# A change to a kernel

A Trainium2 kernel in raw Bass. Each change is traced through the code before it is run; then its result is given, and at the end why.

## The inputs

From the reference program:

~~~python
D_MODEL = 2048
BATCH = 1
SEQ = 1024
DEPTH = 1
DEC_BATCH = 8
DEC_SEQ = 8
PAST_LEN = 1024
PAGE_SIZE = 128
HEAD_DIM = 128
DIL_PAIRS = ((128, 1), (512, 4), (2048, 16))
N_GROUPS_A = len(DIL_PAIRS)
HEADS_PER_GROUP_A = 4
N_QH_A = N_GROUPS_A * HEADS_PER_GROUP_A
N_KVH_A = HEADS_PER_GROUP_A
WIDTH_A = HEADS_PER_GROUP_A * HEAD_DIM
WINDOW_MAX = 2048
N_QH_B = 8
N_KVH_B = 2
WIDTH_B = N_QH_B * HEAD_DIM
N_IDX_HEADS = 4
IDX_DIM = 64
TOPK_MAX = 256
BLOCK = 128
ROPE_THETA = 10000.0
EPS = 1e-6
SPLIT_SIZES = (N_QH_A * HEAD_DIM, N_KVH_A * HEAD_DIM, N_KVH_A * HEAD_DIM, WIDTH_A,
               N_QH_B * HEAD_DIM, N_KVH_B * HEAD_DIM, N_KVH_B * HEAD_DIM, WIDTH_B,
               N_IDX_HEADS * IDX_DIM, IDX_DIM, N_IDX_HEADS, D_MODEL, D_MODEL)
D_IN = sum(SPLIT_SIZES)
kernel_name = 'hybrid_dilated_dsa_gated_decode_step'
_drawn_inputs = setup_inputs
def setup_inputs(seed: int = 0) -> dict:
    key = jax.random.key(seed)
    ks = jax.random.split(key, 20)
    n_pages = PAST_LEN // PAGE_SIZE
    n_pool = (5 * DEC_BATCH * n_pages + 3) // 4
    win_buf = min(WINDOW_MAX, PAST_LEN)
    def nrm(k, shape, s=1.0):
        return s * jax.random.normal(k, shape, jnp.float32)
    page_table = jax.random.permutation(ks[7], n_pool)[: DEC_BATCH * n_pages].reshape(DEC_BATCH, n_pages).astype(jnp.int32)
    return {
        'x_prompt': nrm(ks[0], (BATCH, SEQ, D_MODEL)),
        'x_sample': nrm(ks[1], (DEC_BATCH, DEC_SEQ, D_MODEL)),
        'cache_win_k': nrm(ks[2], (DEPTH, DEC_BATCH, win_buf, N_KVH_A, HEAD_DIM)),
        'cache_win_v': nrm(ks[3], (DEPTH, DEC_BATCH, win_buf, N_KVH_A, HEAD_DIM)),
        'cache_k': nrm(ks[4], (DEPTH, n_pool, PAGE_SIZE, N_KVH_B, HEAD_DIM)),
        'cache_v': nrm(ks[5], (DEPTH, n_pool, PAGE_SIZE, N_KVH_B, HEAD_DIM)),
        'cache_idx_k': nrm(ks[6], (DEPTH, n_pool, PAGE_SIZE, IDX_DIM)),
        'page_table': page_table,
        'c_prompt': nrm(ks[8], (BATCH, D_MODEL)),
        'c_sample': nrm(ks[9], (DEC_BATCH, D_MODEL)),
        'g_norm': 1.0 + nrm(ks[10], (DEPTH, D_MODEL), 0.02),
        'w_ada': nrm(ks[11], (DEPTH, D_MODEL, 3 * D_MODEL), D_MODEL ** -0.5),
        'b_ada': nrm(ks[12], (DEPTH, 3 * D_MODEL), 0.02),
        'w_in': nrm(ks[13], (DEPTH, D_MODEL, D_IN), D_MODEL ** -0.5),
        'w_pa': nrm(ks[14], (DEPTH, WIDTH_A, D_MODEL), WIDTH_A ** -0.5),
        'w_pb': nrm(ks[15], (DEPTH, WIDTH_B, D_MODEL), WIDTH_B ** -0.5),
        'w_out': nrm(ks[16], (DEPTH, D_MODEL, D_MODEL), D_MODEL ** -0.5),
        'g_final': 1.0 + nrm(ks[17], (D_MODEL,), 0.02),
    }
def setup_inputs(seed=0):
    import zlib
    import numpy as np
    out = dict(_drawn_inputs(seed))
    spreads = {}
    factors = {'g_norm': 3.166, 'g_final': 2.826}
    for name, (base, spread) in spreads.items():
        noise = np.random.default_rng([zlib.crc32(name.encode()), seed]).standard_normal(out[name].shape)
        drawn = base * np.exp(spread * noise) if base else spread * noise
        out[name] = __import__('jax').numpy.asarray(drawn.astype(out[name].dtype))
    for name, factor in factors.items():
        out[name] = (out[name] * factor).astype(out[name].dtype)
    return out
~~~

## The kernel

This version passes the check below. Parts that the changes do not touch are left out, as marked.

~~~python
from contextlib import ExitStack
import numpy as np
import concourse.bass as bass
from concourse import mybir
F32 = mybir.dt.float32
F32R = mybir.dt.float32r
BF16 = mybir.dt.bfloat16
I32 = mybir.dt.int32
ALU = mybir.AluOpType
ACT = mybir.ActivationFunctionType
AX = mybir.AxisListType.X
P = 128
D = 2048
KT = D // P
SEQ = 1024
NB, NT = 8, 8
SMP = NB * NT
TOK = SEQ + SMP
QT = SEQ // P
TT = QT + 1
PAST = 1024
PAGES = PAST // P
POOL_PAGES = 80
HD = 128
HA, HB, KVB, GRP = 4, 8, 2, 3
IH, ID = 4, 64
TOPK = 256
EPS = 1e-6
SCALE = HD ** -0.5
# ... lines 30 to 37 left out
T_QA, T_KA, T_VA, T_ZA = N_IDX, N_IDX + 12, N_IDX + 16, N_IDX + 20
T_QB, T_KB, T_VB, T_ZB = N_IDX + 24, N_IDX + 32, N_IDX + 34, N_IDX + 36
T_G = N_IDX + N_MAIN
# ... lines 41 to 46 stand in the diff
        half = dim // 2
        inv = np.exp(np.arange(half, dtype=np.float32) * np.float32(-np.log(10000.0) / half)).astype(np.float32)
        ang = (pos[None, :] * inv[:, None]).astype(np.float32)
# ... lines 50 to 53 left out
    t["rot"] = np.stack([*rot(HD), *rot(ID)]).astype(np.float32)
# ... lines 55 to 62 left out
    rows = np.arange(96)
# ... lines 64 to 88 left out
def need(eng, sem, value):
    if not (isinstance(value, int) and value <= 0):
        eng.wait_ge(sem, value)
def decode_step(nc, ins, outs, scr):
    ctx = ExitStack()
    with ctx:
        base = (nc.sbuf_base + 63) // 64 * 64
        def at(name, shape, dt, off):
            return nc.alloc_sbuf_tensor_at(name, shape, dt, offset=base + off)
        def sem(name):
            return ctx.enter_context(nc.semaphore(name))
        banks = ctx.enter_context(nc.psum_tensor("banks", [P, 8, 512], F32))
        ident = at("ident", [P, P], F32, 0)
        identb = at("identb", [P, P], BF16, 512)
        mod_t = at("mod_t", [P, 48, 9], F32, 768)
        gmod = at("gmod", [P, KT, 9], F32, 2496)
        bada_t = at("bada_t", [P, 48], F32, 3072)
        gn_t = at("gn_t", [P, KT], F32, 3264)
# ... lines 107 to 118 stand in the diff
        gn_r = at("gn_r", [KT, P], F32, H_HI + 49664)
        W0 = H_LO + KT * TOK * 4
        w_hi = at("w_hi", [P, 2, KT, P], F32R, W0)
        w_lo = at("w_lo", [P, 2, KT, P], F32R, W0 + 16384)
        w_raw = at("w_raw", [P, KT, P], F32, W0 + 32768)
        rot_cos = at("rot_cos", [P, TOK], F32, W0 + 40960)
        rot_sin = at("rot_sin", [P, TOK], F32, W0 + 45312)
        col = at("col", [P, 2, TOK], F32, W0 + 49664)
# ... lines 127 to 130 left out
        pages_i = at("pages_i", [P, PAGES, NB, ID], F32, W0)
# ... lines 132 to 135 left out
        qi_pair = at("qi_pair", [P, IH, NB // 2, SMP], F32, W0 + 50176)
        relu_s = at("relu_s", [P, 2, TOK], F32, W0 + 54272)
        wi_r = at("wi_r", [IH, TOK], F32, W0 + 62976)
        wi_tok = at("wi_tok", [P, TT, IH], F32, W0 + 67328)
        diag = at("diag", [P, P], F32, W0 + 67488)
        mask_i = at("mask_i", [SMP, SMP], F32, W0 + 68000)
        acc = at("acc", [P, 2, TOK], F32, W0)
        pages_n = at("pages_n", [1, NB * PAGES], I32, 4064)
# ... lines 144 to 149 stand in the diff
        c_turned = sem("c_turned")
        c_copied = sem("c_copied")
        x_landed = [sem(f"x_landed{i}") for i in range(2)]
        x_ssum = sem("x_ssum")
        x_root = sem("x_root")
        x_rstd = sem("x_rstd")
        x_scaled = sem("x_scaled")
# ... lines 157 to 163 stand in the diff
        hs_mul = sem("hs_mul")
        hs_set = sem("hs_set")
        hi_set = sem("hi_set")
        lo_set = sem("lo_set")
        w_landed = sem("w_landed")
        w_hi_set = sem("w_hi_set")
        w_lo_set = sem("w_lo_set")
        chunk_done = sem("chunk_done")
        chunk_free = sem("chunk_free")
# ... lines 173 to 178 stand in the diff
        idx_copied = sem("idx_copied")
        idx_pair_set = sem("idx_pair_set")
        score_done = sem("score_done")
# ... lines 182 to 190 left out
        x_tiles = [(ins["x_prompt"][0, t * P:(t + 1) * P, :], P) for t in range(QT)]
        x_tiles.append((ins["x_sample"].rearrange("b t d -> (b t) d"), SMP))
        w_in = ins["w_in"][0]
        w_ada = ins["w_ada"][0]
        def load_tile(sp, t, src, width=P):
            need(sp, w_lo_set, t)
            sp.dma_start(w_raw[:, :, 0:width], src.rearrange("(k p) n -> p k n", p=P)).then_inc(w_landed, 16)
        def split_hi(act, t, par, width=P):
            act.wait_ge(w_landed, 16 * (t + 1))
            need(act, chunk_done, 3 * (t - 1))
            nc.scalar.copy(w_hi[:, par, :, 0:width], w_raw[:, :, 0:width]).then_inc(w_hi_set, 1)
        def split_lo(dve, t, par, width=P):
            dve.wait_ge(w_hi_set, t + 1)
            nc.vector.tensor_tensor(w_lo[:, par, :, 0:width], w_raw[:, :, 0:width], w_hi[:, par, :, 0:width],
                                    ALU.subtract).then_inc(w_lo_set, 1)
        def products(pe, t, par, width=P):
            pe.wait_ge(w_lo_set, t + 1)
            for c, (a, b) in enumerate(CHUNKS):
                need(pe, chunk_free, 3 * t + c - 2)
                for k in range(KT):
# ... lines 211 to 213 left out
                    mm = nc.tensor.matmul(dst, w_lo[:, par, k, 0:width], h_hi[:, k, a:b], start=False,
                                          stop=(k == KT - 1))
                mm.then_inc(chunk_done, 1)
# ... lines 217 to 222 left out
        def leave_rotated(dve, t, par, earlier, rotated, half, rows=P, plain=0, between=None):
            need(dve, col_stored[par], 16 * earlier)
            for c, (a, b) in enumerate(CHUNKS):
# ... lines 226 to 238 left out
                nc.vector.tensor_tensor(col[0:rows, par, a:b], rot_a[0:rows, s, 0:n], rot_b[0:rows, s, 0:n],
                                        ALU.add).then_inc(rot_set, 1)
                if between:
                    between(dve)
        IDX_SRC = [(w_in[:, COL_QI:COL_QI + P], P), (w_in[:, COL_QI + P:COL_QI + 2 * P], P),
                   (w_in[:, COL_KI:COL_KI + ID + IH], ID + IH)]
        RUNS = [(T_QA, 4, "rot", True), (T_QA + 8, 4, "rot", True), (T_VA, 2, ACT.Copy, False),
                (T_ZA, 2, ACT.Silu, False), (T_QB, 5, "rot", False), (T_VB, 1, ACT.Copy, False),
                (T_ZB, 4, ACT.Silu, True), *[(T_G + 8 * n, 4, ACT.Sigmoid, True) for n in range(4)]]
        ROUNDS = TOPK // 8 // 8
# ... lines 249 to 254 stand in the diff
        v_tok = at("v_tok", [P, TT, VW], F32, A0 + 26112)
        q_tile = at("q_tile", [P, 2, GRP * HA + HB, P], F32, A0 + 53760)
        p_buf = at("p_buf", [P, 2, 15 * P], F32, A0 + 74240)
        p_t = at("p_t", [P, 2, SEQ], F32, A0 + 89600)
# ... lines 259 to 261 left out
        keep_f = at("keep_f", [P, SEQ], F32, A0 + 126208)
# ... lines 263 to 305 left out
        T_BANK, O_BANK = 6, 7
# ... lines 307 to 348 left out
        def act_attention(act):
# ... lines 350 to 366 left out
            for n in range(NJ + 4):
                if n < NJ:
                    act.wait_ge(nmx_set, n + 1)
                    need(act, t_done, 0 if n < 2 else last_use(n - 2) + 1)
                    nc.scalar.activation(p_buf[:, n % 2, 0:width_of(n)], flat(s_bank(n), P, width_of(n)), ACT.Exp,
                                         bias=nmx[:, n:n + 1], scale=SCALE, accum_out=lsum[:, n:n + 1])\
# ... lines 373 to 447 left out
        def pe_attention(pe):
# ... lines 449 to 472 left out
            def scores(n):
# ... lines 474 to 487 left out
                for lhs, kh, key0, width, mask in strips:
                    for a, b in pieces(at_col, width):
# ... lines 490 to 492 left out
                        if mask is not None:
                            mm = nc.tensor.matmul(dst, identb[:], mask[:, a - at_col:b - at_col], start=False, stop=True)
                        else:
                            mm = nc.tensor.matmul(dst[:, width - P:width], identb[:], mask_b[:, 14 * P:15 * P],
# ... lines 497 to 653 left out
        def act_sample(act):
            def keys_out(base):
                for j in range(1, KU, 2):
                    h, half = key_group(j)
# ... lines 658 to 661 left out
            def body(b, par, half, last):
                act.wait_ge(nma_set, b + 1)
                if not isinstance(b, int) or b >= 1:
                    act.wait_ge(so_done, b)
                nc.scalar.activation(pa_s[:], flat(0, 96, NK), ACT.Exp, bias=row_s[0:96, NMA:NMA + 1], scale=SCALE,
                                     accum_out=row_s[0:96, LA:LA + 1]).then_inc(ea_done, 1)
                act.wait_ge(nmb_set, b + 1)
                nc.scalar.activation(pb_s[:], flat(3, SMP, NK), ACT.Exp, bias=row_s[0:SMP, NMB:NMB + 1], scale=SCALE,
                                     accum_out=row_s[0:SMP, LB:LB + 1]).then_inc(eb_done, 1)
                base = b * SU + KU
                if not last:
                    keys_out(base)
                else:
                    base = base - KU
                act.wait_ge(st_done, base + KU + 3)
                nc.scalar.copy(pb_t[:, 0:PAGES, :], banks[:, 6, :].rearrange("p (c r) -> p c r", c=PAGES))\
                    .then_inc(st_out[0], 1)
                act.wait_ge(st_done, base + KU + 4)
                nc.scalar.copy(pb_t[0:SMP, PAGES, :], banks[0:SMP, 7, 0:SMP]).then_inc(st_out[1], 1)
            each_sequence(act, body)
            act_merge(act)
        def dve_sample(dve):
            def keys_out(base):
                for j in range(0, KU, 2):
                    h, half = key_group(j)
# ... lines 687 to 691 left out
            def body(b, par, half, last):
                col1 = lambda c, r0=0, r1=96: row_s[r0:r1, c:c + 1]
                def link(ins_, sem_, per, k):
                    ins_.then_inc(sem_, 1)
                    dve.wait_ge(sem_, b * per + k)
                dve.wait_ge(sa_done, b + 1)
                link(nc.vector.tensor_reduce(col1(MXA), flat(0, 96, NK), AX, ALU.max), sa_step, 3, 1)
                for g in range(GRP):
                    last_i = nc.vector.tensor_copy(row_s[0:32, MX3 + g:MX3 + g + 1], col1(MXA, 32 * g, 32 * g + 32))
                link(last_i, sa_step, 3, 2)
                link(nc.vector.tensor_reduce(row_s[0:32, MXC:MXC + 1], row_s[0:32, MX3:MX3 + GRP], AX, ALU.max),
                     sa_step, 3, 3)
                for g in range(GRP):
                    last_i = nc.vector.tensor_scalar(col1(NMA, 32 * g, 32 * g + 32), row_s[0:32, MXC:MXC + 1], -SCALE,
                                                     None, ALU.mult)
                last_i.then_inc(nma_set, 1)
                dve.wait_ge(sb_done, b + 1)
                link(nc.vector.tensor_reduce(col1(MXB, 0, SMP), flat(3, SMP, NK), AX, ALU.max), sb_step, 1, 1)
                nc.vector.tensor_scalar(col1(NMB, 0, SMP), col1(MXB, 0, SMP), -SCALE, None, ALU.mult)\
                    .then_inc(nmb_set, 1)
                base = b * SU + KU
                if not last:
                    keys_out(base)
                else:
                    base = base - KU
                dve.wait_ge(la_sum, b + 1)
                nc.vector.reciprocal(col1(RA), banks[0:96, 2, 256:257]).then_inc(ra_set, 1)
                dve.wait_ge(ra_set, b + 1)
                nc.vector.tensor_scalar(pa_s[:], pa_s[:], col1(RA), None, ALU.mult).then_inc(pa_set, 1)
                dve.wait_ge(eb_done, b + 1)
                nc.vector.reciprocal(col1(RB, 0, SMP), col1(LB, 0, SMP)).then_inc(rb_set, 1)
                dve.wait_ge(rb_set, b + 1)
                nc.vector.tensor_scalar(pb_s[:], pb_s[:], col1(RB, 0, SMP), None, ALU.mult).then_inc(pb_set, 1)
                by_group = lambda rows, bank, a, c: banks[0:rows, bank, a:a + 96 * c].rearrange(
                    "p (c g r) -> p c r g", c=c, g=GRP)
                dve.wait_ge(st_done, base + KU + 1)
                nc.vector.tensor_reduce(pa_t[:, 0:5, :], by_group(P, 6, 0, 5), AX, ALU.add).then_inc(st_out[0], 1)
                dve.wait_ge(st_done, base + KU + 2)
                nc.vector.tensor_reduce(pa_t[:, 5:8, :], by_group(P, 7, 0, 3), AX, ALU.add)
                nc.vector.tensor_reduce(pa_t[0:SMP, 8:9, :], by_group(SMP, 7, 288, 1), AX, ALU.add)\
                    .then_inc(st_out[1], 1)
                dve.wait_ge(so_done, b + 1)
                nc.vector.tensor_copy(o_s[:, :, bass.ds(b * NT, NT)],
                                      banks[:, 2, 128:224].rearrange("p (m n) -> p m n", n=NT)).then_inc(so_out, 1)
            each_sequence(dve, body)
            dve_merge(dve)
        def pe_sample(pe):
            def turn_keys(base, earlier, par):
                for j in range(KU):
                    h, half = key_group(j)
                    if not isinstance(earlier, int) or earlier + j // 2 > 0:
                        pe.wait_ge(st_out[j % 2], earlier + j // 2)
                    src = win_k[:, par] if h < HA else pool_k[:, par]
# ... lines 745 to 755 left out
            def body(b, par, half, last):
# ... lines 757 to 763 left out
                for a, z, bank in strips():
# ... lines 765 to 769 left out
                    mm = nc.tensor.matmul(dst, identb[0:96, 0:96], mask, start=False, stop=True)
                mm.then_inc(sa_done, 1)
                for a, z, bank in strips():
# ... lines 773 to 777 left out
                    mm = nc.tensor.matmul(banks[0:SMP, 3 + bank, 0:z - a], rep_own[:, par, :], keep_sb[:, a:z],
# ... lines 779 to 814 left out
                for kv in range(KVB):
                    dst = banks[:, 2, 160 + kv * 32:160 + (kv + 1) * 32]
                    c0 = (HA + kv) * HD
                    for c in range(PAGES + 1):
                        v = pool_v[:, par, c, kv * HD:(kv + 1) * HD] if c < PAGES else v_tok[0:SMP, QT, c0:c0 + HD]
                        w = pb_t[0:P if c < PAGES else SMP, c, kv * 32:(kv + 1) * 32]
                        mm = nc.tensor.matmul(dst, v, w, start=(c == 0), stop=(c == PAGES))
# ... lines 822 to 834 left out
        merged = at("merged", [P, 2, TOK], F32, W0 + 58368)
# ... lines 836 to 853 left out
        m_set = sem("m_set")
# ... lines 855 to 881 left out
        w_pa, w_pb, w_out = ins["w_pa"][0], ins["w_pb"][0], ins["w_out"][0]
        y_tiles = [(outs["y_prompt"][0, t * P:(t + 1) * P, :], P) for t in range(QT)]
        y_tiles.append((outs["y_sample"].rearrange("b t d -> (b t) d"), SMP))
        def sp_merge(sp):
            sp.wait_ge(o_s_stored, 16)
            for k in range(KO):
                need(sp, og_set, k - 1)
                z = T_ZA + k if k < KA else T_ZB + k - KA
# ... lines 890 to 900 stand in the diff
            column_tiles(sp, load_merge)
            sp.wait_ge(u_done, 3 * KT)
            sp.wait_ge(m_set, 3 * KT)
# ... lines 904 to 906 left out
            for k in range(KT):
                need(sp, m_lo_set, k - 1)
                sp.dma_start(m_in[:, k % 2, :], scr["merged"][k]).then_inc(m_landed[k % 2], 16)
# ... lines 910 to 914 left out
            sp.dma_start(g_row[:], ins["g_final"].rearrange("(o n) -> o n", o=1).to_broadcast([P, D])).then_inc(g_landed, 16)
            for i in range(2):
                sp.wait_ge(r_stored[i], 32 * (KT // 2))
            for t in range(TT):
                rows = ROWS_OF(t)
                need(sp, y_sum, t - 1)
                sp.dma_start(r_row[0:rows, t % 2, :], scr["resid"][t * P:t * P + rows, :]).then_inc(row_landed[t % 2], 16)
                sp.dma_start(x_row[0:rows, t % 2, :], x_tiles[t][0]).then_inc(row_landed[t % 2], 16)
        def pool_merge(pool):
            def store_merged(c, par, half):
                pool.wait_ge(m_set, 3 * c + 3)
                pool.dma_start(scr["merged"][bass.ds(c, 1)][0], merged[:, par, :]).then_inc(m_stored[par], 16)
            column_tiles(pool, store_merged)
            def store_resid(c, par, half):
                pool.wait_ge(r_copied, 3 * c + 3)
                cols = bass.ds(c * P, P)
                pool.dma_start(scr["resid"][0:SEQ, cols].rearrange("(t p) n -> p t n", p=P), r_tok[:, par, 0:QT, :])\
                    .then_inc(r_stored[par], 16)
                pool.dma_start(scr["resid"][SEQ:TOK, cols], r_tok[0:SMP, par, QT, :]).then_inc(r_stored[par], 16)
# ... lines 934 to 938 left out
            pool.wait_ge(y_stored[0], 16 * ((TT + 1) // 2))
            pool.wait_ge(y_stored[1], 16 * (TT // 2))
            pool.wait_ge(kv_stored, 16 * 10)
        def act_merge(act):
            for k in range(KO):
                act.wait_ge(og_set, k + 1)
                nc.scalar.copy(o_hi[:, k, :], og[:, k % 2, :]).then_inc(o_hi_set, 1)
            def split_merge(c, par, half):
                act.wait_ge(u_landed, 32 * c + 32)
                need(act, u_done, (c - 1) * 3)
                nc.scalar.copy(w_hi[:, par, 0:KO, :], w_raw[:, 0:KO, :]).then_inc(u_hi_set, 1)
            column_tiles(act, split_merge)
            for k in range(KT):
                act.wait_ge(m_landed[k % 2], 16 * (k // 2 + 1))
                nc.scalar.copy(h_hi[:, k, :], m_in[:, k % 2, :]).then_inc(m_hi_set, 1)
# ... lines 954 to 977 left out
            for t in range(TT):
                rows = ROWS_OF(t)
                act.wait_ge(y_sum, t + 1)
                nc.scalar.activation(y_sq[0:rows, :], y_row[0:rows, t % 2, :], ACT.Square,
                                     accum_out=ssum[0:rows, t:t + 1]).then_inc(y_ssum, 1)
                act.wait_ge(y_ssum, t + 1)
                nc.scalar.activation(rstd[0:rows, t:t + 1], ssum[0:rows, t:t + 1], ACT.Sqrt, bias=epst[0:rows, :],
                                     scale=1.0 / D).then_inc(y_root, 1)
# ... lines 986 to 1077 left out
        def pe_merge(pe):
            def three_passes(dst, par, ks, a, b, hi, lo):
                for k in ks:
                    nc.tensor.matmul(dst, w_hi[:, par, k, :], hi[:, k, a:b], start=(k == ks[0]), stop=False)
                    nc.tensor.matmul(dst, w_hi[:, par, k, :], lo[:, k, a:b], start=False, stop=False)
                    mm = nc.tensor.matmul(dst, w_lo[:, par, k, :], hi[:, k, a:b], start=False, stop=(k == ks[-1]))
# ... lines 1084 to 1128 left out
        def index_scores(dve):
# ... lines 1130 to 1138 left out
            for h in range(IH):
                src = qi_t[ID * (h % 2):ID * (h % 2) + ID, h // 2, SEQ:TOK].rearrange(
# ... lines 1141 to 1152 left out
            for j, t in enumerate(PICKS):
# ... lines 1154 to 1158 left out
                for h in range(IH):
# ... lines 1160 to 1164 left out
                    else:
                        nc.vector.scalar_tensor_tensor(out=out, in0=relu_s[0:rows, n % 2, 0:width],
                                                       scalar=wi_tok[0:rows, t, h:h + 1], in1=out, op0=ALU.mult,
                                                       op1=ALU.add).then_inc(acc_step, 1)
# ... lines 1169 to 1171 left out
                nc.vector.tensor_tensor(tail, tail, mask_i[:] if t == QT else diag[:], ALU.add).then_inc(acc_set, 1)
        @block.sync
        def _(sp):
            sp.dma_start(c_rows[0:8, :], ins["c_sample"]).then_inc(small_in, 16)
            sp.dma_start(c_rows[8:9, :], ins["c_prompt"]).then_inc(small_in, 16)
# ... lines 1177 to 1213 stand in the diff
            sp.dma_start(rot_cos[:], ins["rot"][0]).then_inc(rot_ready, 16)
            sp.dma_start(rot_sin[:], ins["rot"][1]).then_inc(rot_ready, 16)
            load_tile(sp, N_IDX + 1, w_in[:, P:2 * P])
            with sp.Fori(1, N_MAIN // 2) as i:
                for u in range(2):
                    load_tile(sp, 2 * i + (N_IDX + u), w_in[:, bass.ds(i * (2 * P) + u * P, P)])
            with sp.Fori(0, N_GATE // 2) as i:
                for u in range(2):
                    load_tile(sp, 2 * i + (T_G + u), w_in[:, bass.ds(i * (2 * P) + (COL_G + u * P), P)])
            sp_attention(sp)
        @block.gpsimd
        def _(pool):
            nc.gpsimd.memset(ident[:], 0.0).then_inc(ident_set, 1)
            pool.wait_ge(ident_set, 1)
            nc.gpsimd.affine_select(out=ident[:], in_=ident[:], compare_op=ALU.not_equal, fill=1.0, base=0,
                                    pattern=[[-1, P]], channel_multiplier=1).then_inc(ident_set, 1)
# ... lines 1230 to 1235 stand in the diff
                pool.dma_start(scr["proj"][t, 0:rows, :], col[0:rows, t % 2, :]).then_inc(col_stored[t % 2], 16)
            for j, t in enumerate(PICKS):
                pool.wait_ge(acc_set, j + 1)
                pool.dma_start(scr["score"][j], acc[:, j % 2, :]).then_inc(acc_stored[j % 2], 16)
            rotated = 3 * N_IDX
            picks = 0
            for first, pairs, how, pick in RUNS:
                if pick:
                    if picks:
                        pool.wait_ge(mask_picked, 2 * picks)
                        pool.dma_start(scr["keep"][picks - 1], work[:]).then_inc(mask_stored, 16)
# ... lines 1247 to 1250 left out
                    pool.dma_start(work[:], scr["score"][picks]).then_inc(work_landed, 16)
                    picks += 1
                with pool.Fori(0, pairs) as i:
                    for u in range(2):
# ... lines 1255 to 1259 left out
                        pool.dma_start(scr["proj"][bass.ds(2 * i + (first + u), 1)][0], col[:, par, :])\
# ... lines 1261 to 1264 left out
            pool.dma_start(scr["keep"][picks - 1], work[:]).then_inc(mask_stored, 16)
            pool_attention(pool)
        @block.scalar
# ... lines 1268 to 1292 stand in the diff
                need(act, lo_set, k - 1)
                nc.scalar.activation(h_f[:, k % 2, 0:SEQ], xn_t[:, k, 0:SEQ], ACT.Identity,
                                     bias=mod_t[:, k, 8:9], scale=gmod[:, k, 8:9]).then_inc(hp_set, 1)
                act.wait_ge(hp_set, k + 1)
                act.wait_ge(hs_set, k + 1)
                nc.scalar.copy(h_hi[:, k, :], h_f[:, k % 2, :]).then_inc(hi_set, 1)
# ... lines 1299 to 1307 left out
            for t in PICKS:
                rows, width = ROWS_OF(t), WIDTH_OF(t)
                for h in range(IH):
                    act.wait_ge(score_done, n + 1)
                    need(act, acc_step, n - 1)
                    nc.scalar.activation(relu_s[0:rows, n % 2, 0:width],
                                         banks[0:rows, 3 * (n % 2):3 * (n % 2) + 3, :].rearrange(
                                             "p b n -> p (b n)")[:, 0:width],
                                         ACT.Relu, scale=IH ** -0.5 * ID ** -0.5).then_inc(relu_set, 1)
# ... lines 1317 to 1328 left out
                leave_act(act, t, t % 2, t // 2, ACT.Sigmoid)
            act_attention(act)
# ... lines 1331 to 1348 stand in the diff
            nc.vector.scalar_tensor_tensor(out=gmod[:], in0=mod_t[:, KT:2 * KT, :], scalar=1.0,
                                           in1=gn_t[:, :, None].to_broadcast([P, KT, 9]), op0=ALU.add,
                                           op1=ALU.mult).then_inc(gmod_set, 1)
            dve.wait_ge(gmod_set, 1)
            dve.wait_ge(x_copied, 4 * TT)
            for k in range(KT):
# ... lines 1355 to 1361 left out
                nc.vector.tensor_tensor(rows_s, rows_s, by_token(mod_t), ALU.add).then_inc(hs_set, 1)
                if k >= 1:
                    dve.wait_ge(hi_set, k)
                    nc.vector.tensor_tensor(h_lo[:, k - 1, :], h_f[:, (k - 1) % 2, :], h_hi[:, k - 1, :],
                                            ALU.subtract).then_inc(lo_set, 1)
            dve.wait_ge(hi_set, KT)
            nc.vector.tensor_tensor(h_lo[:, KT - 1, :], h_f[:, (KT - 1) % 2, :], h_hi[:, KT - 1, :],
                                    ALU.subtract).then_inc(lo_set, 1)
# ... lines 1370 to 1406 left out
                    picked(dve, picks)
            dve_attention(dve)
# ... lines 1409 to 1440 stand in the diff
            pe.wait_ge(idx_landed, 6 * 16)
            for t in range(TT):
                rows = x_tiles[t][1]
# ... lines 1444 to 1450 stand in the diff
                for q in range(4):
                    m = n % 2 * 4 + q
                    tr = nc.tensor.transpose(
                        banks[:, 6 + n % 2, q * P:(q + 1) * P],
                        pages_i[:, m, 2 * (n // 2):2 * (n // 2) + 2, :].rearrange("p b d -> p (b d)"), ident[:])
# ... lines 1456 to 1458 left out
            for t in PICKS:
                rows, width = ROWS_OF(t), WIDTH_OF(t)
                for h in range(IH):
                    need(pe, relu_set, n - 1)
                    keys = (ki_hi, ki_lo)[h % 2]
                    for a in range(0, width, 512):
                        b = min(a + 512, width)
                        dst = banks[0:rows, 3 * (n % 2) + a // 512, 0:b - a]
                        if t < QT or a == PAST:
                            mm = nc.tensor.matmul(dst, qi_t[:, h // 2, t * P:t * P + rows], keys[:, a:b],
                                                  start=True, stop=True)
                        else:
                            for j in range(NB // 2):
                                mm = nc.tensor.matmul(dst, qi_pair[:, h, j, :], past_t[:, j, a:b], start=(j == 0),
                                                      stop=(j == NB // 2 - 1))
                    mm.then_inc(score_done, 1)
# ... lines 1475 to 1480 left out
_INS = ["x_prompt", "x_sample", "cache_win_k", "cache_win_v", "cache_k", "cache_v", "cache_idx_k", "page_table",
        "c_prompt", "c_sample", "g_norm", "w_ada", "b_ada", "w_in", "w_pa", "w_pb", "w_out", "g_final"]
_OUTS = [("y_prompt", (1, SEQ, D)), ("y_sample", (NB, NT, D)),
         ("win_k_prompt", (1, 1, SEQ, HA, HD)), ("win_v_prompt", (1, 1, SEQ, HA, HD)),
         ("k_prompt", (1, 1, SEQ, KVB, HD)), ("v_prompt", (1, 1, SEQ, KVB, HD)), ("idx_k_prompt", (1, 1, SEQ, ID)),
# ... lines 1486 to 1492 stand in the diff
    from concourse import mybir as _mybir
    from concourse.bass_utils import run_bass_kernel_spmd as _run
    nc = _bacc.Bacc("TRN2", target_bir_lowering=False, num_devices=1)
    arrays, ins, outs = {}, {}, {}
    given = {name: _np.ascontiguousarray(inputs[name]) for name in _INS}
    given.update(shape_tables())
    for name, a in given.items():
        arrays[f"in_{name}"] = a
        ins[name] = nc.dram_tensor(f"in_{name}", a.shape, _mybir.dt.from_np(a.dtype), kind="ExternalInput").ap()
    for name, shape in _OUTS:
        outs[name] = nc.dram_tensor(f"out_{name}", shape, _mybir.dt.float32, kind="ExternalOutput").ap()
    scr = {name: nc.dram_tensor(f"scratch_{name}", shape, _mybir.dt.float32, kind="Internal").ap()
# ... lines 1505 to 1508 left out
~~~

## The check

Each version is built for the chip and then run in the instruction-level simulator with its race detector on. The run must end, and the outputs must be finite and agree with the reference within bounds. A version can fail by a data race, a semaphore race, a deadlock, NaN or inf, wrong values, a read of memory that it has not written, or a refusal by the build. The simulator fills memory that was never written with NaN and refuses most reads of bytes that still belong to an earlier tile.

## Change 1, to the kernel above

~~~diff
--- before.py
+++ after.py
@@ -41,6 +41,7 @@
 N_PROJ = T_G + N_GATE
 ADA_C = 256
 ADA_N = 3 * D // ADA_C
+ADA_S = ADA_N // QT
 def shape_tables():
     pos = np.concatenate([np.arange(SEQ), np.tile(PAST + np.arange(NT), NB)]).astype(np.float32)
     def rot(dim):
@@ -107,12 +108,12 @@
         ssum = at("ssum", [P, 16], F32, 3328)
         rstd = at("rstd", [P, 16], F32, 3392)
         epst = at("epst", [P, 1], F32, 3456)
-        c_t = at("c_t", [P, KT, 9], F32, 3488)
         H_HI, H_LO = 4352, 4352 + KT * TOK * 4
         h_hi = at("h_hi", [P, KT, TOK], F32R, H_HI)
         h_lo = at("h_lo", [P, KT, TOK], F32R, H_LO)
         xn_t = at("xn_t", [P, KT, TOK], F32, H_LO)
         ada_w = at("ada_w", [P, 2, KT, ADA_C], F32, H_HI)
+        ada_hi = at("ada_hi", [P, 2, KT // 2, ADA_C], F32R, H_HI + 50176)
         c_rows = at("c_rows", [9, D], F32, H_HI + 32768)
         c_silu = at("c_silu", [9, D], F32, H_HI + 40960)
         bada_r = at("bada_r", [48, P], F32, H_HI + 49152)
@@ -144,6 +145,10 @@
         x_in = at("x_in", [P, 2, D], F32, W0)
         x_sq = at("x_sq", [P, D], F32, W0 + 16384)
         h_f = at("h_f", [P, 2, TOK], F32, W0 + 16384)
+        ada_lo = at("ada_lo", [P, 2, KT // 2, ADA_C], F32R, W0 + 24576)
+        c_hl = at("c_hl", [P, KT, 18], F32R, W0 + 49664)
+        fold = at("fold", [18, 9], F32, W0 + 50816)
+        mod_r = at("mod_r", [18, 2, ADA_C], F32, W0 + 50944)
         small_in = sem("small_in")
         ident_set = sem("ident_set")
         c_act = sem("c_act")
@@ -157,7 +162,11 @@
         x_turned_bank = sem("x_turned_bank")
         x_copied = sem("x_copied")
         ada_landed = [sem(f"ada_landed{i}") for i in range(2)]
+        ada_hi_set = sem("ada_hi_set")
+        ada_lo_set = sem("ada_lo_set")
         ada_used = sem("ada_used")
+        mod_r_set = sem("mod_r_set")
+        ada_folded = sem("ada_folded")
         mod_set = sem("mod_set")
         gmod_set = sem("gmod_set")
         hp_set = sem("hp_set")
@@ -173,6 +182,7 @@
         rot_ready = sem("rot_ready")
         rot_set = sem("rot_set")
         idx_landed = sem("idx_landed")
+        idx_copies = sem("idx_copies")
         idx_pages = sem("idx_pages")
         idx_zeroed = sem("idx_zeroed")
         idx_turned = sem("idx_turned")
@@ -249,6 +259,12 @@
         PICKS = [*range(2, QT), QT]
         ROWS_OF = lambda t: SMP if t == QT else P
         WIDTH_OF = lambda t: TOK if t == QT else (t + 1) * P
+        def first_steps(eng, body):
+            body(0, 0, 0)
+            body(1, 1, 0)
+            with eng.Fori(1, QT // 2) as i:
+                body(2 * i, 0, i)
+                body(2 * i + 1, 1, i)
         A0 = H_HI
         k_t = at("k_t", [P, HA + KVB, TOK], F32, A0)
         VW = (HA + KVB) * HD
@@ -890,11 +906,11 @@
                 sp.dma_start(o_in[:, k % 2, :], scr["att"][k]).then_inc(oz_landed[k % 2], 16)
                 sp.dma_start(z_in[:, k % 2, :], scr["proj"][z]).then_inc(oz_landed[k % 2], 16)
             def load_merge(c, par, half):
+                cols = bass.ds(c * P, P)
                 need(sp, u_lo_set, c)
-                need(sp, m_set, (c - 1) * 3)
-                cols = bass.ds(c * P, P)
                 sp.dma_start(w_raw[:, 0:KA, :], w_pa[:, cols].rearrange("(k p) n -> p k n", p=P)).then_inc(u_landed, 16)
                 sp.dma_start(w_raw[:, KA:KO, :], w_pb[:, cols].rearrange("(k p) n -> p k n", p=P)).then_inc(u_landed, 16)
+                need(sp, m_set, (c - 1) * 3)
                 for x in range(2):
                     sp.dma_start(gates[:, par, x, :], scr["proj"][bass.ds(c + (T_G + x * KT), 1)][0])\
                         .then_inc(gate_landed[par], 16)
@@ -1177,37 +1193,31 @@
             sp.dma_start(bada_r[:], ins["b_ada"][0].rearrange("(k p) -> k p", p=P)).then_inc(small_in, 16)
             sp.dma_start(gn_r[:], ins["g_norm"][0].rearrange("(k p) -> k p", p=P)).then_inc(small_in, 16)
             sp.dma_start(pages_n[:], ins["page_table"].rearrange("(o b) n -> o (b n)", o=1)).then_inc(small_in, 16)
-            for t, (src, rows) in enumerate(x_tiles):
-                need(sp, x_turned_bank, 4 * (t - 1))
-                sp.dma_start(x_in[0:rows, t % 2, :], src).then_inc(x_landed[t % 2], 16)
-                if t < 2:
-                    sp.dma_start(ada_w[:, t], w_ada[:, t * ADA_C:(t + 1) * ADA_C].rearrange(
-                        "(k p) n -> p k n", p=P)).then_inc(ada_landed[t], 16)
+            sp.dma_start(x_in[0:SMP, 0, :], x_tiles[QT][0]).then_inc(x_landed[0], 16)
+            def load_step(t, u, i):
+                need(sp, x_turned_bank, 4 * t)
+                sp.dma_start(x_in[:, 1 - u, :], ins["x_prompt"][0, bass.ds(t * P, P), :]).then_inc(x_landed[1 - u], 16)
+                for n in range(ADA_S):
+                    need(sp, ada_lo_set, (t * ADA_S + n) * 2 - 2)
+                    sp.dma_start(ada_w[:, (u + n) % 2], w_ada[:, bass.ds(t * (ADA_S * ADA_C) + n * ADA_C, ADA_C)]
+                                 .rearrange("(k p) n -> p k n", p=P)).then_inc(ada_landed[(u + n) % 2], 16)
+            first_steps(sp, load_step)
             sp.dma_start(rot_cos[:], ins["rot"][2]).then_inc(rot_ready, 16)
             sp.dma_start(rot_sin[:], ins["rot"][3]).then_inc(rot_ready, 16)
-            with sp.Fori(1, ADA_N // 2) as i:
-                for u in range(2):
-                    sp.wait_ge(ada_used, 2 * i + u - 1)
-                    sp.dma_start(ada_w[:, u], w_ada[:, bass.ds(i * (2 * ADA_C) + u * ADA_C, ADA_C)].rearrange(
-                        "(k p) n -> p k n", p=P)).then_inc(ada_landed[u], 16)
             for t, (src, width) in enumerate(IDX_SRC):
                 load_tile(sp, t, src, width)
             sp.wait_ge(chunk_done, 3 * N_IDX)
             sp.wait_ge(rot_set, 3 * N_IDX)
             sp.wait_ge(col_stored[0], 32)
             sp.wait_ge(col_stored[1], 16)
+            sp.wait_ge(idx_copies, 16 * NB * PAGES)
+            sp.dma_start(pages_i[:].rearrange("p c b d -> p (c b) d"), scr["pages"].rearrange("n p d -> p n d")).then_inc(idx_pages, 16)
             sp.dma_start(qi_t[:], scr["proj"][0:2].rearrange("m p n -> p m n")).then_inc(idx_landed, 16)
             sp.dma_start(ki_hi[0:ID, :], scr["proj"][2, 0:ID, :]).then_inc(idx_landed, 16)
             sp.dma_start(ki_lo[ID:P, :], scr["proj"][2, 0:ID, :]).then_inc(idx_landed, 16)
             sp.dma_start(wi_r[:], scr["proj"][2, ID:ID + IH, :]).then_inc(idx_landed, 16)
             sp.dma_start(diag[:], ins["mask_p"][:, 14 * P:15 * P]).then_inc(idx_landed, 16)
             sp.dma_start(mask_i[:], ins["mask_i"]).then_inc(idx_landed, 16)
-            sp.wait_ge(small_in, 80)
-            for b in range(NB):
-                with sp.Fori(0, PAGES) as j:
-                    page = sp.value_load(pages_n[0:1, bass.ds(j + b * PAGES, 1)], min_val=0, max_val=POOL_PAGES - 1)
-                    sp.dma_start(pages_i[:, bass.ds(j, 1), b, :].rearrange("p o d -> p (o d)"),
-                                 ins["cache_idx_k"][0, bass.ds(page, 1)][0]).then_inc(idx_pages, 16)
             sp.wait_ge(acc_stored[0], 16 * 4)
             sp.wait_ge(acc_stored[1], 16 * 3)
             load_tile(sp, N_IDX, w_in[:, 0:P])
@@ -1230,6 +1240,14 @@
             nc.gpsimd.memset(epst[:], EPS).then_inc(ident_set, 1)
             pool.wait_ge(ident_set, 3)
             nc.gpsimd.tensor_copy(identb[:], ident[:]).then_inc(ident_set, 1)
+            nc.gpsimd.tensor_tensor(fold[:], ident[0:18, 0:9], ident[0:18, 9:18], ALU.add).then_inc(ident_set, 1)
+            pool.wait_ge(small_in, 80)
+            for b in range(NB):
+                with pool.Fori(0, PAGES) as j:
+                    page = pool.value_load(pages_n[0:1, bass.ds(j + b * PAGES, 1)], min_val=0,
+                                           max_val=POOL_PAGES - 1)
+                    pool.dma_start(scr["pages"][bass.ds(j * NB + b, 1)][0],
+                                   ins["cache_idx_k"][0, bass.ds(page, 1)][0]).then_inc(idx_copies, 16)
             for t in range(N_IDX):
                 rows = IDX_SRC[t][1]
                 pool.wait_ge(rot_set, 3 * (t + 1))
@@ -1268,25 +1286,47 @@
         def _(act):
             act.wait_ge(small_in, 80)
             nc.scalar.activation(c_silu[:], c_rows[:], ACT.Silu).then_inc(c_act, 1)
-            def square(t):
-                rows = x_tiles[t][1]
-                act.wait_ge(x_landed[t % 2], 16 * (t // 2 + 1))
-                nc.scalar.activation(x_sq[0:rows, :], x_in[0:rows, t % 2, :], ACT.Square,
-                                     accum_out=ssum[0:rows, t:t + 1]).then_inc(x_ssum, 1)
-                act.wait_ge(x_ssum, t + 1)
-                act.wait_ge(ident_set, 4)
-                nc.scalar.activation(rstd[0:rows, t:t + 1], ssum[0:rows, t:t + 1], ACT.Sqrt, bias=epst[0:rows, :],
-                                     scale=1.0 / D).then_inc(x_root, 1)
-            square(0)
-            for t in range(TT):
-                rows = x_tiles[t][1]
-                if t + 1 < TT:
-                    square(t + 1)
+            def square(par, half, rows):
+                act.wait_ge(x_landed[par], half * 16 + 16)
+                nc.scalar.activation(x_sq[0:rows, :], x_in[0:rows, par, :], ACT.Square,
+                                     accum_out=ssum[0:rows, par:par + 1]).then_inc(x_ssum, 1)
+            def root(s, par, rows):
+                act.wait_ge(x_ssum, s + 1)
+                nc.scalar.activation(rstd[0:rows, par:par + 1], ssum[0:rows, par:par + 1], ACT.Sqrt,
+                                     bias=epst[0:rows, :], scale=1.0 / D).then_inc(x_root, 1)
+            def turned_rows(s, cols, rows):
                 for q in range(4):
-                    act.wait_ge(x_turned_bank, 4 * t + q + 1)
-                    nc.scalar.copy(xn_t[:, 4 * q:4 * q + 4, t * P:t * P + rows],
+                    act.wait_ge(x_turned_bank, 4 * s + (q + 1))
+                    nc.scalar.copy(xn_t[:, 4 * q:4 * q + 4, cols],
                                    banks[:, 4 + q, :].rearrange("p (k r) -> p k r", k=4)[:, :, 0:rows])\
                         .then_inc(x_copied, 1)
+            def modulation_rows(c, par):
+                act.wait_ge(ada_used, 2 * c + 2)
+                need(act, ada_folded, c - 1)
+                nc.scalar.copy(mod_r[:, par, :], banks[0:18, 2 + par, 0:ADA_C]).then_inc(mod_r_set, 1)
+            act.wait_ge(ident_set, 5)
+            square(0, 0, SMP)
+            root(0, 0, SMP)
+            def step(t, u, i):
+                square(1 - u, i + u, P)
+                root(t + 1, 1 - u, P)
+                if isinstance(t, int) and t == 0:
+                    turned_rows(0, slice(SEQ, TOK), SMP)
+                else:
+                    turned_rows(t, bass.ds((t - 1) * P, P), P)
+                for n in range(ADA_S):
+                    par = (u + n) % 2
+                    act.wait_ge(ada_landed[par], i * (16 * ADA_S) + ((ADA_S * u + n) // 2 + 1) * 16)
+                    c = t * ADA_S + n
+                    for h in range(2):
+                        need(act, ada_used, c * 2 + (h - 1))
+                        nc.scalar.copy(ada_hi[:, h], ada_w[:, par, KT // 2 * h:KT // 2 * (h + 1), :])\
+                            .then_inc(ada_hi_set, 1)
+                    if not isinstance(c, int) or c >= 1:
+                        modulation_rows(c - 1, 1 - par)
+            first_steps(act, step)
+            modulation_rows(ADA_N - 1, (ADA_N - 1) % 2)
+            turned_rows(QT, slice(SEQ - P, SEQ), P)
             act.wait_ge(gmod_set, 1)
             act.wait_ge(x_copied, 4 * TT)
             for k in range(KT):
@@ -1331,18 +1371,29 @@
         @block.vector
         def _(dve):
             dve.wait_ge(c_turned, 1)
-            nc.vector.tensor_copy(c_t[:], banks[:, 0, 0:KT * 9].rearrange("p (k n) -> p k n", k=KT)).then_inc(c_copied, 1)
+            c_view = banks[:, 0, 0:KT * 9].rearrange("p (k n) -> p k n", k=KT)
+            nc.vector.tensor_copy(c_hl[:, :, 0:9], c_view).then_inc(c_copied, 1)
+            dve.wait_ge(c_copied, 1)
+            nc.vector.tensor_tensor(c_hl[:, :, 9:18], c_view, c_hl[:, :, 0:9], ALU.subtract).then_inc(c_copied, 1)
             nc.vector.tensor_copy(bada_t[:], banks[:, 0, 160:208]).then_inc(c_copied, 1)
             nc.vector.tensor_copy(gn_t[:], banks[:, 0, 144:160]).then_inc(c_copied, 1)
-            for t in range(TT):
-                rows = x_tiles[t][1]
-                dve.wait_ge(x_root, t + 1)
-                nc.vector.reciprocal(rstd[0:rows, t:t + 1], rstd[0:rows, t:t + 1]).then_inc(x_rstd, 1)
-                dve.wait_ge(x_rstd, t + 1)
-                nc.vector.tensor_scalar(x_in[0:rows, t % 2, :], x_in[0:rows, t % 2, :], rstd[0:rows, t:t + 1], None,
+            def scale_rows(s, par, rows):
+                dve.wait_ge(x_root, s + 1)
+                nc.vector.reciprocal(rstd[0:rows, par:par + 1], rstd[0:rows, par:par + 1]).then_inc(x_rstd, 1)
+                dve.wait_ge(x_rstd, s + 1)
+                nc.vector.tensor_scalar(x_in[0:rows, par, :], x_in[0:rows, par, :], rstd[0:rows, par:par + 1], None,
                                         ALU.mult).then_inc(x_scaled, 1)
-            dve.wait_ge(ada_used, ADA_N)
-            dve.wait_ge(c_copied, 3)
+            scale_rows(0, 0, SMP)
+            def step(t, u, i):
+                scale_rows(t + 1, 1 - u, P)
+                for n in range(ADA_S):
+                    for h in range(2):
+                        dve.wait_ge(ada_hi_set, t * (2 * ADA_S) + (2 * n + h + 1))
+                        nc.vector.tensor_tensor(ada_lo[:, h], ada_w[:, (u + n) % 2, KT // 2 * h:KT // 2 * (h + 1), :],
+                                                ada_hi[:, h], ALU.subtract).then_inc(ada_lo_set, 1)
+            first_steps(dve, step)
+            dve.wait_ge(ada_folded, ADA_N)
+            dve.wait_ge(c_copied, 4)
             nc.vector.tensor_tensor(mod_t[:], banks[:, 1, 0:48 * 9].rearrange("p (k n) -> p k n", k=48),
                                     bada_t[:, :, None].to_broadcast([P, 48, 9]), ALU.add).then_inc(mod_set, 1)
             dve.wait_ge(mod_set, 1)
@@ -1409,32 +1460,46 @@
         @block.tensor
         def _(pe):
             pe.wait_ge(c_act, 1)
-            pe.wait_ge(ident_set, 4)
+            pe.wait_ge(ident_set, 5)
             pe.wait_ge(small_in, 80)
             for k in range(KT):
                 nc.tensor.transpose(banks[:, 0, k * 9:(k + 1) * 9], c_silu[:, k * P:(k + 1) * P], ident[0:9, 0:9])
             nc.tensor.transpose(banks[:, 0, 144:160], gn_r[:], ident[0:KT, 0:KT])
             nc.tensor.transpose(banks[:, 0, 160:208], bada_r[:], ident[0:48, 0:48]).then_inc(c_turned, 1)
-            for t in range(TT):
-                rows = x_tiles[t][1]
-                pe.wait_ge(x_scaled, t + 1)
+            def turn_rows(s, par, rows):
+                pe.wait_ge(x_scaled, s + 1)
                 for q in range(4):
-                    need(pe, x_copied, 4 * (t - 1) + q + 1)
+                    need(pe, x_copied, 4 * s + (q - 3))
                     for k in range(4 * q, 4 * q + 4):
                         tr = nc.tensor.transpose(banks[:, 4 + q, (k % 4) * P:(k % 4) * P + rows],
-                                                 x_in[0:rows, t % 2, k * P:(k + 1) * P], ident[0:rows, 0:rows])
+                                                 x_in[0:rows, par, k * P:(k + 1) * P], ident[0:rows, 0:rows])
                     tr.then_inc(x_turned_bank, 1)
-            pe.wait_ge(c_copied, 3)
-            def modulation(slot, chunk, column):
-                pe.wait_ge(ada_landed[slot], 16 * (chunk + 1))
+            def fold_rows(c, par):
+                pe.wait_ge(mod_r_set, c + 1)
                 for m in range(ADA_C // P):
-                    for k in range(KT):
-                        mm = nc.tensor.matmul(column(m), ada_w[:, slot, k, m * P:(m + 1) * P], c_t[:, k, :],
-                                              start=(k == 0), stop=(k == KT - 1))
-                mm.then_inc(ada_used, 1)
-            with pe.Fori(0, ADA_N // 2) as i:
-                for u in range(2):
-                    modulation(u, i, lambda m: banks[:, 1, bass.ds(i * 36 + (2 * u + m) * 9, 9)])
+                    mm = nc.tensor.matmul(banks[:, 1, bass.ds(c * 18 + m * 9, 9)], mod_r[:, par, m * P:(m + 1) * P],
+                                          fold[:], start=True, stop=True)
+                mm.then_inc(ada_folded, 1)
+            turn_rows(0, 0, SMP)
+            pe.wait_ge(c_copied, 4)
+            def step(t, u, i):
+                for n in range(ADA_S):
+                    c, par = t * ADA_S + n, (u + n) % 2
+                    need(pe, mod_r_set, c - 1)
+                    for h in range(2):
+                        pe.wait_ge(ada_lo_set, c * 2 + (h + 1))
+                        for k in range(KT // 2):
+                            kk = KT // 2 * h + k
+                            nc.tensor.matmul(banks[0:18, 2 + par, 0:ADA_C], c_hl[:, kk, :], ada_hi[:, h, k, :],
+                                             start=(kk == 0), stop=False, skip_group_check=True)
+                            mm = nc.tensor.matmul(banks[0:9, 2 + par, 0:ADA_C], c_hl[:, kk, 0:9], ada_lo[:, h, k, :],
+                                                  start=False, stop=(kk == KT - 1), skip_group_check=True)
+                        mm.then_inc(ada_used, 1)
+                    if not isinstance(c, int) or c >= 1:
+                        fold_rows(c - 1, 1 - par)
+                turn_rows(t + 1, 1 - u, P)
+            first_steps(pe, step)
+            fold_rows(ADA_N - 1, (ADA_N - 1) % 2)
             pe.wait_ge(lo_set, KT)
             for t in range(N_IDX):
                 products(pe, t, t % 2, IDX_SRC[t][1])
@@ -1444,7 +1509,7 @@
                 tr = nc.tensor.transpose(banks[0:rows, 6, t * IH:(t + 1) * IH], wi_r[:, t * P:t * P + rows],
                                          ident[0:IH, 0:IH])
             tr.then_inc(idx_turned, 1)
-            pe.wait_ge(idx_pages, 16 * NB * PAGES)
+            pe.wait_ge(idx_pages, 16)
             pe.wait_ge(idx_pair_set, 2)
             for n in range(NB // 2 * PAGES // 4):
                 need(pe, idx_copied, n - 1)
@@ -1486,7 +1551,8 @@
          ("win_k_sample", (1, NB, NT, HA, HD)), ("win_v_sample", (1, NB, NT, HA, HD)),
          ("k_sample", (1, NB, NT, KVB, HD)), ("v_sample", (1, NB, NT, KVB, HD)), ("idx_k_sample", (1, NB, NT, ID))]
 _SCRATCH = [("proj", (N_PROJ, P, TOK)), ("score", (7, P, TOK)), ("keep", (7, P, TOK)), ("att", (HA + HB, P, TOK)),
-            ("merged", (KT, P, TOK)), ("resid", (TOK, D))]
+            ("merged", (KT, P, TOK)), ("resid", (TOK, D)),
+            ("pages", (PAGES * NB, P, ID))]
 def kernel(**inputs):
     import numpy as _np
     import concourse.bacc as _bacc
~~~

### Trace

1. Hunks in order.
 - ADA_S = 24 // 8 = 3.
 - `c_t` goes; `ada_hi`, `ada_lo`, `c_hl`, `fold` and `mod_r` are placed over H_HI and W0.
 - New semaphores: ada_hi_set, ada_lo_set, mod_r_set, ada_folded, idx_copies.
 - `first_steps` runs steps 0, 1, then a loop for 2 to 7.
 - `load_merge` moves its m_set wait below the w_raw loads.
 - SP: x rows and ada chunks interleave; the page gather becomes one DMA from scratch.
 - Pool: builds `fold`, copies pages to scr["pages"].
 - ACT: splits ada_w into ada_hi, copies the modulation rows.
 - DVE: c_hl, row scaling, ada_lo.
 - PE: three-product modulation in banks 2 and 3, fold into bank 1.
 - idx_pages wait becomes 16; scratch gains `pages`.

2. x rows. The sample is stream 0 in slot 0, and prompt tile t is stream t+1 in slot 1-u. Does a load overwrite a slot still in use? Stream t+1 replaces stream t-1, and `need(sp, x_turned_bank, 4 * t)` means streams 0 to t-1 are transposed. For t=2 the wait is 8. ACT's `square(1 - u, i + u, P)` waits 16*(i+u)+16: t=0 gives 16 on slot 1, t=1 gives 32 on slot 0 (second load there), t=7 (i=3) gives 80, the fifth. These agree. ssum and rstd are per slot; stream s+2's square waits for its x load, which comes after stream s was turned, so rstd was consumed.

3. ada_w. Chunk c = 3t+n uses slot (u+n)%2, which equals c%2. The load waits ada_lo_set >= 2c-2, so both halves of chunk c-2 are subtracted; chunk 2 waits 2, chunk 23 waits 44. ACT waits 16*(3i + (3u+n)//2 + 1), which is 16*(c//2+1): c=5 gives 48, c=23 gives 192. PE no longer reads ada_w, so that slot is safe.

4. ada_hi and ada_lo halves. ACT writes half h of chunk c after ada_used >= 2c+h-1, which is chunk c-1's half h consumed. DVE writes ada_lo only after that ada_hi_set, so PE's earlier reads are covered as well. PE waits ada_lo_set >= 2c+h+1. Closed for the cycle between these three engines.

5. PSUM and fold. Does the group reset its own partial sum? Only kk=0 of the hi product starts, over partitions 0 to 17; the lo products add to rows 0 to 8, the same quadrant. The Trainium skill's PSUM page says a start clears bits for the bank and the quadrants written, so nothing is lost. Bank 2+par is reused after mod_r_set >= c-1, meaning chunk c-2 was copied. mod_r slot reuse waits ada_folded >= c-1. fold is ident[0:18,0:9] + ident[0:18,9:18], summing rows r and r+9: c_hi*(w_hi+w_lo) plus c_lo*w_hi. Written by Pool, fifth ident_set increment, and PE waits for 5. In bank 1 each fold is a one-matmul overwrite, and column c*18+m*9 ends at 432. Sound.

6. Deadlock? PE step t multiplies chunks 3t to 3t+2, then turns stream t+1. ACT step t first roots stream t+1, then copies stream t, turned in PE step t-1, and then splits. SP needs stream t-1 turned, done in PE step t-2. PE's fold of c-1 follows the products of c, and ACT's copy of rows c-1 needs only ada_used 2c. No cycle appears.

7. Pages. The scratch row j*NB+b matches the view `p (c b) d`; 64 copies are awaited at `16 * NB * PAGES` = 1024 before the load, and one load increments 16, which PE awaits. The Trainium skill's DMA page counts a full 16 as landed data. Pool's small_in wait of 80 matches five loads.

8. Memory at H_HI. ada_w ends at 32768, c_rows at 40960, c_silu at 49152, bada_r at 49664, gn_r at 50176; ada_hi holds 2*8*256*4 = 16384 and ends at 66560, under h_hi's 69632. h_hi is written only after gmod_set, which follows ADA_N folds. Nothing collides.

9. Memory at W0. x_in ends at 16384, x_sq at 24576. ada_lo runs from 24576 for 16384 bytes, to 40960: half 0 is 24576 to 32768, half 1 is 32768 to 40960. rot tables fill 40960 to 49664; c_hl 49664 to 50816, fold to 50852, mod_r 50944 to 52992. h_f (16384 to 25088) touches ada_lo half 0 but is written after gmod_set. col (from 49664) is written after the first products, which await lo_set. w_raw is `[P, KT, P]` F32 at W0+32768: 16*128*4 = 8192 bytes, exactly ada_lo half 1. Who orders those two?

10. The writer of w_raw is `load_tile(sp, 0, ...)`. Its only wait is `need(sp, w_lo_set, t)`, and with t=0 `need` emits nothing. SP's preceding lines are the two rot loads, without waits, and before them chunk 23's load, whose wait is ada_lo_set >= 44. At that point chunks 22 and 23 remain: DVE must still write ada_lo[:, 1] for both (increments 46 and 48), and PE must read both. SP issues the w_raw DMA with none of that awaited. Does the queue help? The DMA itself holds back nothing on DVE or PE. Chunk 23's own data must land before DVE can process it, and the w_raw load needs no part of that. No semaphore links the w_raw write to DVE's writes or PE's reads of half 1.

11. Could the former code have covered it? There `sp` waited only on ada_used for the ada_w slots, and the w_raw bytes had no other early tenant; ada_lo is new there. The overlap therefore has no guard, and the SP region between first_steps and load_tile is printed in full.

12. load_merge: w_raw still waits u_lo_set c, and gates still wait for m_set before their load. No fault seen.

13. Ranking: the unordered overlap in step 10 stands on every schedule, since no wait exists. Wrong values in the last modulation chunk, or a ruined first index weight tile, may follow, but the race detector meets the unordered writes first. The forecast is a data race on ada_lo half 1 against w_raw.

Verdict before the run: it fails with a data race (chance of passing: 4 in 100).

### Result

The version failed with a data race.

~~~text
RaceCondition: Single-core race (core 0)
WRITE(w_raw_69) without proper synchronization with prior op READ(ada_lo_93) which is PE instruction #876, but this WRITE is only synchronized with PE instructions through #858. The current op is SDMA packets on HWDGE queue of SP (qSPDynamicHW) engines 0,1,2,3,4,5,6,7,8,9,10,11,12,13,14,15 (#40 on engine 0).
Prior Instruction I-8016 :  PE Matmult out=[dt.float32@banks_set+1536:[[4096, 9], [1, 256]]] in=[dt.float32r@ada_lo_93_set+2048:[[4096, 128], [1, 256]], dt.float32r@c_hl_94_set+144:[[288, 128], [1, 9]]] start_tensor_calc=False stop_tensor_calc=False tile_size=(128, 32) tile_position=(0, 0) 
Current Instruction I-283 :  SP DMACopy out=[dt.float32@w_raw_69_set:[[2048, 128], [128, 16], [1, 128]]] in=[dt.float32@in_w_in_set+5632:[[10052, 128], [1286656, 16], [1, 128]]] queue=qSPDynamicHW mode=Copy oob_is_err=True cce_op=AluOpType.bypass single_packet=False ant_dge_precooked=True  update:S[w_landed]+=16
~~~

## Trying a fix

Step 10 found this fault: w_raw_69 is the `w_raw` load from the SP queue, and ada_lo_93 at +2048 is half 1, read for kk=8 into bank 3 (+1536). PE #876 lies beyond the synchronized #858. SP needs `ada_used` at 2 * ADA_N before tile 0.

~~~diff
--- before.py
+++ after.py
@@ -1205,4 +1205,5 @@
             sp.dma_start(rot_cos[:], ins["rot"][2]).then_inc(rot_ready, 16)
             sp.dma_start(rot_sin[:], ins["rot"][3]).then_inc(rot_ready, 16)
+            sp.wait_ge(ada_used, 2 * ADA_N)
             for t, (src, width) in enumerate(IDX_SRC):
                 load_tile(sp, t, src, width)
~~~

PE increments `ada_used` twice for each of 24 chunks, so 48 comes after its last read of `ada_lo`, and through `ada_lo_set` after the last DVE write. All SP loads those products need are issued earlier, so the wait should not deadlock. It adds no memory. The `col`, `h_f` and `pages_i` overlaps look ordered by later waits; a second fault in left-out lines or in the float32r products remains the risk. Chance of passing: 85 in 100.

The patched version passed the check.

The run confirms that waiting for 48 closes the reported race and, in the simulator, deadlocks nothing; the patched version was not run on a chip. The patch cures the fault and keeps every hunk of the change. Since the last half-1 products bring the count to 48, it gives up only the overlap of the first `w_raw` load, and of what SP issues after it, with the last modulation products. No run tested any hunk alone.

## Why change 1 failed

The deciding rule is in the code and the message: a DMA that reuses bytes must be ordered after their last use. Before the change these lines needed none, as `w_raw` shared its bytes with no early buffer. A chip would be harmed (not run): the load could overwrite low parts still being multiplied, or DVE could overwrite weights. The Trainium skill's DMA page places such waits on the issuing sequencer.

The trace in hindsight. Step 9 decided it by placing `w_raw` on `ada_lo` half 1, and step 10 found that SP issues the load with no wait at t = 0. Step 10 falls short in "chunks 22 and 23 remain": an `ada_lo_set` of 44 proves only that DVE wrote chunk 21's half 1, so PE's reads of that half were open as well, which makes three chunks, 21 to 23. Step 6 falls short in "needs only `ada_used` 2c": the copy of rows c-1 also waits for `ada_folded` of c-2, but those folds come earlier on PE, so its conclusion holds. Step 13 is off in "meets the unordered writes first": the detector named a write against a read, not two writes. The pass of the patched version settles, for the simulator, the doubts closed in steps 2 to 8 and 12 on slots, banks, folding, deadlock, pages and `load_merge`. No second fault was named.

To carry over. When a change gives a new buffer bytes that a later DMA also uses, check that the first load into them is ordered after the buffer's last read and last write, by its own wait or by a chain of waits; a guard such as `need(..., t)` is empty at t = 0, and a producer's count does not show that the consumer is done.
